# A change to a kernel

A Trainium2 kernel in raw Bass. Each change is traced through the code before it is run; then its result is given, and at the end why.

## The inputs

From the reference program:

~~~python
D_MODEL = 1024
BATCH = 1
SEQ = 1024
DEPTH = 1
DEC_BATCH = 8
DEC_SEQ = 4
PAST_LEN = 4096
PAGE_SIZE = 128
HEAD_DIM = 64
ATT_HEADS = 8
ATT_KV_HEADS = 2
ATT_REP = ATT_HEADS // ATT_KV_HEADS
CMP_BLOCK = 32
CMP_STRIDE = 16
CMP_HIDDEN = 64
SEL_BLOCK = 64
SEL_TOPN = 16
WINDOW = 512
SEL_Q_BLOCK = 64
WIN_Q_BLOCK = 128
N_BUCKETS = 32
MAX_DISTANCE = 128
SSD_HEADS = 8
SSD_HEAD_DIM = 64
SSD_GROUPS = 2
SSD_REP = SSD_HEADS // SSD_GROUPS
SSD_STATE = 64
SSD_CONV = 4
SSD_CHUNK = 128
D_ATT = ATT_HEADS * HEAD_DIM
D_SSD = SSD_HEADS * SSD_HEAD_DIM
D_MIX = D_ATT + D_SSD
D_KV = ATT_KV_HEADS * HEAD_DIM
D_CONV = D_SSD + 2 * SSD_GROUPS * SSD_STATE
D_FF = ((8 * D_MODEL // 3 + 255) // 256) * 256
OFF_KV = D_ATT
OFF_GATE = OFF_KV + 6 * D_KV
OFF_Z = OFF_GATE + 3 * ATT_HEADS
OFF_XBC = OFF_Z + D_SSD
OFF_DT = OFF_XBC + D_CONV
D_IN = OFF_DT + SSD_HEADS
RMS_EPS = 1e-6
SEL_FORCE = 1e30
kernel_name = 'hymba_nsa_ssd_step'
~~~

The reference program's inputs, by name, type and shape:

~~~text
x_prompt: float32 [1, 1024, 1024]
x_sample: float32 [8, 4, 1024]
cache_k_cmp: float32 [1, 320, 128, 2, 64]
cache_v_cmp: float32 [1, 320, 128, 2, 64]
cache_k_sel: float32 [1, 320, 128, 2, 64]
cache_v_sel: float32 [1, 320, 128, 2, 64]
cache_k_win: float32 [1, 8, 512, 2, 64]
cache_v_win: float32 [1, 8, 512, 2, 64]
state_conv: float32 [1, 8, 3, 768]
state_ssm: float32 [1, 8, 8, 64, 64]
page_table: int32 [8, 32]
norm_mix: float32 [1, 1024]
w_in: float32 [1, 1024, 2592]
q_norm: float32 [1, 64]
k_norm: float32 [1, 64]
cmp_pe: float32 [1, 2, 32, 64]
cmp_w1: float32 [1, 2, 32, 64, 64]
cmp_w2: float32 [1, 2, 64, 64]
rel_bias: float32 [32, 8]
conv_w: float32 [1, 4, 768]
conv_b: float32 [1, 768]
dt_bias: float32 [1, 8]
a_log: float32 [1, 8]
d_skip: float32 [1, 8]
ssd_norm: float32 [1, 512]
w_out: float32 [1, 1024, 1024]
norm_ffn: float32 [1, 1024]
w_gate: float32 [1, 1024, 2816]
w_up: float32 [1, 1024, 2816]
w_down: float32 [1, 2816, 1024]
~~~

## The kernel

This version passes the check below. Parts that the changes do not touch are left out, as marked.

~~~python
import math
from collections import deque, namedtuple
from contextlib import ExitStack, contextmanager
import numpy as np
import concourse.bass as bass
from concourse import mybir
from concourse.alu_op_type import AluOpType as ALU
ACT = mybir.ActivationFunctionType
AX = mybir.AxisListType
F32 = mybir.dt.float32
U32 = mybir.dt.uint32
I32 = mybir.dt.int32
P = 128
DM, SEQ, DB, DS, PAST, PAGE = 1024, 1024, 8, 4, 4096, 128
HD, NH, NG, REP = 64, 8, 2, 4
CSTRIDE, CHID, SELB, TOPN, WIN = 16, 64, 64, 15, 512
NBUCK, MAXDIST = 32, 128
DKV = NG * HD
DATT, DSSD, DCONV = NH * HD, 512, 768
# ... lines 20 to 27 left out
NT = SEQ // P
NS = DB * DS
KT = DM // P
TOK = SEQ + NS
# ... lines 32 to 35 left out
HI, LO = 0, 1
# ... lines 37 to 42 left out
    parts = {
        "ident": np.eye(P),
        "eps": np.full((P, 1), EPS),
        "ones": np.ones((P, P)),
        "tri": p[:, None] <= p[None, :],
        "far": np.where(p[None, :] > p[:, None], 0.0, NEG),
# ... lines 49 to 60 left out
    at, out = 0, []
# ... lines 62 to 73 left out
        half = NBUCK // 2
# ... lines 75 to 90 left out
def stage(nc, names):
    with ExitStack() as ctx:
        found = {}
        nums = []
        for name in names.split():
            count = 1
            if "*" in name:
                name, count = name.split("*")
            sems = [ctx.enter_context(nc.semaphore(f"{name}_{i}")) for i in range(int(count))]
            nums += [x.num for x in sems]
            found[name] = sems[0] if count == 1 else sems
        yield named(**found)
        with nc.Block() as block:
            @block.sync
            def _(sp):
                nums.sort()
                first = 0
                for i in range(1, len(nums) + 1):
                    if i == len(nums) or nums[i] != nums[i - 1] + 1:
                        sp.sem_clear(range(nums[first], nums[i - 1] + 1))
                        first = i
class Chain:
    def __init__(self, engine, sem):
        self.engine, self.sem, self.n = engine, sem, 0
    def __call__(self, instruction):
        self.n += 1
# ... lines 117 to 123 stand in the diff
W_RING, X_RING, EV_RING, RAW_RING = 3, 3, 3, 3
PIECE = TOK // 3
CONV, ROWS, ZGATE, NORM, SMALL = "conv", "rows", "z", "norm", "small"
def column_blocks():
# ... lines 128 to 132 left out
    out += [(NORM, 2, kv(2)), (NORM, 4, kv(4))]
    return out + [(NORM, 6 + r, [(r * HD, HD), (REP * HD + r * HD, HD)]) for r in range(REP)]
# ... lines 135 to 141 stand in the diff
    n = NT + 1
    rows = [P] * NT + [NS]
    blocks = column_blocks()
    kind = [x[0] for x in blocks]
# ... lines 146 to 148 left out
    by_act = [kind[b] == CONV for b, p in items]
    taken_before = [sum(1 for x in by_act[:i + 1] if x == by_act[i]) for i in range(N)]
    slot_of = {b: i % EV_RING for i, b in enumerate([b for b in range(len(blocks)) if kind[b] != NORM or blocks[b][1] < 6])}
    norms = [i for i, (b, p) in enumerate(items) if kind[b] == NORM]
    backs = [b for b in range(len(blocks)) if b in slot_of and kind[b] != CONV]
    back_groups = ((0, 4), (4, 8), (8, 9))
    back_at = {b: last_item[b] + (2 if kind[b] == NORM else 1) for b in backs}
# ... lines 156 to 158 left out
    CMP_BLOCKS = (6, 7)
    step = lambda kv, after: last_item[CMP_BLOCKS[kv]] + after
    SECOND_Q = blocks.index((NORM, 7, blocks[-3][2]))
    SOFTPLUS = back_at[kind.index(SMALL)] + 2
    KC_TURN = last_item[FIRST_NORM] + 1
    turn_at = {(0, 0): 3, (0, 1): 4, (1, 1): 5, (2, 0): 6, (2, 1): 7, (3, 1): 8}
    TA, TB, SUMS, SIDE = m.bank[4], m.bank[5], m.bank[6], m.bank[7]
    PROMPT_END = SEQ - 2 * PIECE
    a = Region(nc, m.att_end, m.end)
    ev = a("columns", [P, EV_RING, 3 + TOK])
    raw = a("w_in_raw", [P, RAW_RING, 4, P])
    u = a("u_parts_mix", [P, 2, KT, TOK], F32R)
    wp = a("w_in_parts", [P, W_RING, 2, KT, P], F32R)
    sq = a("squares", [P, 2, PIECE])
# ... lines 173 to 179 stand in the diff
    gains = d_("gains", [P, KT + 2])
    q_gain, k_gain = gains[:, KT:KT + 1], gains[:, KT + 1:KT + 2]
# ... lines 182 to 196 left out
    N_CMP = SEQ // CSTRIDE
# ... lines 198 to 208 left out
    tail = v_("conv_tail", [P, 6, 27])
    q_ = Region(nc, m.qT_start + 2 * SEQ * 4, m.kd_start)
# ... lines 211 to 216 stand in the diff
    dt_parts = [(slice(0, P), slice(0, NT)), (slice(0, NS), slice(NT, NT + 1))]
    raw_of = lambda q: raw_first[:, q, :, :] if q < RAW_RING else raw[:, q % RAW_RING, :, :]
# ... lines 219 to 228 left out
    FIRST_WIN = (SEQ - WIN) // P
    staged = [(b, i) for b in backs for i in range(3) if blocks[b][1] in (0, 1, 2, 4) and kind[b] != ZGATE and kind[b] != SMALL]
    n_stage = {x: k for k, x in enumerate(staged)}
    staged_dmas = [16 * sum(1 for y, (b, i) in enumerate(staged) if y % 2 == k and (blocks[b][1], i) != (4, 0)) for k in range(2)]
    n_back = {(b, i): k for k, (b, i) in enumerate([(b, i) for b in backs for i in range(3)])}
# ... lines 234 to 240 stand in the diff
            return s.first_landed[q] if q < RAW_RING else s.raw_landed[q % RAW_RING]
        def parted(engine, q):
# ... lines 243 to 246 left out
        def taken(engine, i):
            engine.wait_ge(s.taken_a if by_act[i] else s.taken_v, taken_before[i])
        def load_tables(sp):
# ... lines 250 to 254 left out
            sp.dma_start(state[:, :], io.state_conv.rearrange("o b k c -> (o b k) c")).then_inc(s.state_loaded, 16)
# ... lines 256 to 269 left out
        with nc.Block() as block:
            @block.sync
            def _(sp):
# ... lines 273 to 286 left out
                def store_back(b, i):
                    which = blocks[b][1]
                    lo, hi = back_groups[i]
# ... lines 290 to 300 left out
                    if which in (4, 5):
                        lo0, lo, hi = lo, max(lo, FIRST_WIN), hi
                        if hi <= lo:
                            return
                        dst = out_tiles(prompt_out[which])[:, lo - FIRST_WIN:hi - FIRST_WIN, :]
# ... lines 306 to 320 stand in the diff
                        sp.dma_start(flat(dst)[:, 0:WIN - DS, :], flat(old)[:, DS:WIN, :]).then_inc(s.kept, 16)
                def load_compression(kv, j):
# ... lines 323 to 343 left out
                for b in range(W_RING, len(blocks)):
# ... lines 345 to 352 left out
                    if b == 9:
                        sp.wait_ge(s.tail_taken, 2)
                        sp.dma_start(io.p_conv[0, 0, :, :], tail_rows[24:27, :]).then_inc(s.tail_stored, 16)
                        sp.dma_start(io.s_conv.rearrange("o b k c -> (o b k) c"), tail_rows[0:24, :]).then_inc(s.tail_stored, 16)
                        window_caches()
                    done = b - 4
# ... lines 359 to 377 stand in the diff
                                 ).then_inc(s.bias_loaded, 16)
                sp.wait_ge(s.taken_v, taken_before[last_item[SECOND_Q]])
                for q in range(2):
                    double_queries(sp, m, q, 0).then_inc(m.q_first, 16)
                    double_queries(sp, m, q, 0, 1).then_inc(m.q_first, 16)
                flat = lambda o: o.rearrange("o b t g d -> (o b) t (g d)")
                for dst, new in ((io.s_k_win, io.kw_new), (io.s_v_win, io.vw_new)):
                    sp.dma_start(flat(dst)[:, WIN - DS:WIN, :], new.rearrange("(b t) c -> b t c", b=DB)).then_inc(s.kept, 16)
                sp.wait_ge(s.tail_stored, 32)
# ... lines 387 to 389 left out
            def _(pe):
# ... lines 391 to 400 left out
                def product(i, k):
# ... lines 402 to 404 left out
                    if kind[b] == SMALL:
                        for part in (HI, LO):
                            mm = nc.tensor.matmul(bank[0:64, 0:PIECE], w[:, HI, 0:64], u[:, part, k, tokens(p)],
# ... lines 408 to 530 left out
            def _(act):
# ... lines 532 to 552 left out
                def take_conv(i):
# ... lines 554 to 570 left out
                    nc.scalar.activation(m.xc[:, b, 0:SEQ], ev[:, slot_of[b], 0:SEQ], ACT.Identity,
                                         bias=m.convb[:, b:b + 1], scale=m.convw[:, 0, b:b + 1])
# ... lines 573 to 580 left out
                def hide(kv):
                    act.wait_ge(s.added, kv + 1)
                    nc.scalar.activation(hid[:, kv, :, 0:N_CMP - 1], up[:, kv, :, 0:N_CMP - 1], ACT.Silu,
                                         bias=m.cmp_pre[:, kv:kv + 1]).then_inc(s.hidden_done, 1)
                def softplus():
# ... lines 586 to 588 left out
                    nc.scalar.activation(m.alog[:, :], m.alog[:, :], ACT.Exp).then_inc(s.head_decay, 1)
                    for rows_, tiles in dt_parts:
                        nc.scalar.activation(t2[rows_, tiles, :], t2[rows_, tiles, :], ACT.Ln,
                                             bias=c("one")[rows_, :]).then_inc(s.log_ready, 1)
                def square(i):
                    x_ = norms.index(i)
                    act.wait_ge(s.projected, i + 1)
# ... lines 596 to 601 stand in the diff
                    if x_ >= 2:
                        taken(act, norms[x_ - 2])
                    nc.scalar.activation(rs[:, x_ % 2, :], SUMS[:, 0:PIECE], ACT.Sqrt, scale=1.0 / HD, bias=c("eps")).then_inc(s.rooted, 1)
                def copy_back(b, i):
                    k = n_back[b, i]
                    lo, hi = back_groups[i]
# ... lines 608 to 656 left out
                for i, (b, p) in enumerate(items):
# ... lines 658 to 668 left out
                    if b == FIRST_NORM and p == 0:
                        nc.scalar.activation(st[:, 2:4], st[:, 0:2], ACT.Sqrt, scale=1.0 / HD,
                                             bias=c("eps")[0:N_CMP, :]).then_inc(s.kc_root, 1)
# ... lines 672 to 675 left out
                    for b2 in range(W_RING, len(blocks)):
                        if last_item[b2 - W_RING] == i:
                            w_hi(b2, 0)
                            w_hi(b2, 1)
# ... lines 680 to 685 stand in the diff
                        b2 = i - SOFTPLUS - 2
                        act.wait_ge(s.conv_done, 2 * (b2 + 1))
                        nc.scalar.activation(m.xc[:, b2, :], m.xc[:, b2, :], ACT.Silu).then_inc(s.silu_done, 1)
                roots(N - 1)
            @block.gpsimd
            def _(pool):
                def w_lo(b):
                    width = sum(y[1] for y in blocks[b][2])
                    for half in range(2):
# ... lines 695 to 699 left out
                        nc.gpsimd.tensor_tensor(low, raw_of(q)[:, :, 0:width],
                                                wp[:, b % W_RING, HI, 4 * half:4 * half + 4, 0:width].bitcast(F32),
                                                ALU.subtract).then_inc(s.w_ready, 1)
# ... lines 703 to 719 left out
            def _(dve):
# ... lines 721 to 801 left out
                def norm_kc():
                    dve.wait_ge(s.kc_root, 1)
                    dve.wait_ge(m.params_in, 16 * N_PARAMS)
# ... lines 805 to 809 left out
                def take_kc():
# ... lines 811 to 816 stand in the diff
                    for rows_, tiles in dt_parts:
# ... lines 818 to 894 left out
                for i, (b, p) in enumerate(items):
# ... lines 896 to 918 left out
                    if b == FIRST_NORM and p == 1:
# ... lines 920 to 925 stand in the diff
def place_compression(nc, m):
    sb = Region(nc, m.work_end, m.mix_start)
# ... lines 928 to 931 left out
def by_head_pair(ap):
# ... lines 933 to 939 stand in the diff
    xe = sb("x_to_end", [P, 2, DSSD])
    xes = sb("x_to_end_s", [NS, DSSD])
# ... lines 942 to 950 left out
    sums = sb("dta_sums", [P, 3, NT, 8])
# ... lines 952 to 962 left out
    XT, SIDE, SEG0, TURN, Y, YO, ST = 0, 1, 2, 4, 5, 6, 7
    rows = [NS] + [P] * NT
# ... lines 965 to 977 left out
    with stage(nc, "padded zeroed db_ready sums_ready sums_taken ex_ready s0_turned s0_taken cm_ready cpad_ready diag_ready bm_ready "
# ... lines 979 to 981 left out
        with nc.Block() as block:
# ... lines 983 to 1174 left out
            def _(dve):
# ... lines 1176 to 1266 left out
                def finish(i):
                    for g in range(NG):
                        part = out(i)[:, 256 * g:256 * (g + 1)]
# ... lines 1270 to 1297 left out
SUBS = PAGE // CSTRIDE
CW = CSTRIDE * DKV
# ... lines 1300 to 1321 stand in the diff
                [(WINB, t + 1 - win_tiles(t) + k, k * P, P) for k in range(win_tiles(t))] + [(CMP, 0, CC, cmp_keys(t))])
    def fills(u):
        x = tiles(u)
        return [x[i:i + 2] for i in range(0, len(x), 2)]
# ... lines 1326 to 1344 stand in the diff
            @block.sync
            def _(sp):
                def load_sample_compression():
                    for kv in range(2):
                        for j in range(2):
                            src = io.cmp_w1[0, kv, 16 * j:16 * (j + 1), :, :].rearrange("(q s) d h -> (s d) q h", s=2)
                            sp.dma_start(w.w1[:, kv, :, j, :], src).then_inc(s.cmp_loaded, 16)
                        sp.dma_start(w.w2[:, kv, :], io.cmp_w2[0, kv, :, :]).then_inc(s.cmp_loaded, 16)
                def gates_by_row():
                    sp.wait_ge(s.gates_out, 16)
                    for b in range(DB):
                        for g in range(NG):
                            src = bass.AP(io.gate_dram.tensor, b * DS * 3 * NH + g * 3 * REP, [[3 * NH, DS], [3, REP], [1, 3]])
                            p0 = (b % B4) * 32 + g * 16
                            sp.dma_start(m.gate_rows[p0:p0 + 16, b // B4, :], src).then_inc(s.gates_in, 16)
                def sample_bias_tables(p0):
                    for q in range(DS):
                        sp.dma_start(m.srow[p0 + q * REP:p0 + (q + 1) * REP, :],
                                     bass.AP(m.bias_dram.tensor, (p0 // 16) % NG * REP * BCOPIES * BIASW + 127 - q,
                                             [[BCOPIES * BIASW, REP], [1, 132]])).then_inc(s.tables, 16)
# ... lines 1365 to 1389 stand in the diff
                sp.wait_ge(s.gates_in, 16 * DB * NG)
                sp.wait_ge(s.cmp_loaded, 16 * 6)
            @block.tensor
# ... lines 1393 to 1419 stand in the diff
                    F = first_fill[v] + f
                    if F >= 3:
                        copied(pe, F - 3)
                    for k, (br, _, col, width) in enumerate(fills(v)[f]):
                        pe.wait_ge(s.scaled, 2 * v + (1 if br == SEL else 2))
# ... lines 1425 to 1428 left out
                    x.then_inc(s.turned, 1)
                def weigh(v, f):
# ... lines 1431 to 1446 stand in the diff
                            scores(u, i)
# ... lines 1448 to 1465 stand in the diff
                    parts.append((dst[0:widths[-1], whole, :, :], src[0:widths[-1], whole, :, :]))
# ... lines 1467 to 1475 stand in the diff
                    t, g, rp = units[u]
                    n, branch, r = 4 * u + i, i // 2, i % 2
# ... lines 1478 to 1489 stand in the diff
                    x.then_inc(s.exp_done, 1)
                for u in range(U + BEHIND):
                    for i in range(4):
                        if u >= BEHIND:
                            for f in share(u - BEHIND, i):
                                if by_act[first_fill[u - BEHIND] + f]:
                                    copy(act, u - BEHIND, f)
                        if u < U:
# ... lines 1498 to 1504 stand in the diff
                    for r in range(2):
                        p = psel[:, u % RING_P, r, 0:(t + 1) * P]
                        x = nc.gpsimd.tensor_scalar(p, p, scale[:, u, r, SEL:SEL + 1], gate(r, SEL), ALU.mult, ALU.mult)
                    x.then_inc(s.scaled, 1)
                    pool.wait_ge(s.rated, 2 * u + 2)
# ... lines 1510 to 1512 left out
                    x.then_inc(s.scaled, 1)
            @block.vector
            def _(dve):
                chain = Chain(dve, s.dve_c)
                def add_bias(u, i):
# ... lines 1518 to 1538 stand in the diff
                    return chain(x)
                def prepare(u, i):
                    t, g, rp = units[u]
# ... lines 1542 to 1552 stand in the diff
                                                    ALU.min)
                    x.then_inc(s.prepared, 1)
                def rate(u, part):
                    dve.wait_ge(s.exp_done, 4 * u + 2 * part + 2)
                    brs = slice(SEL, SEL + 1) if part == 0 else slice(CMP, WINB + 1, WINB - CMP)
                    sc = scale[:, u, :, brs]
                    chain(nc.vector.tensor_scalar(sc, sums[:, u, :, brs], 1e-30, None, ALU.max))
                    nc.vector.reciprocal(sc, sc).then_inc(s.rated, 1)
                def take_o(v):
# ... lines 1562 to 1586 stand in the diff
HW_ = CSTRIDE * DKV // 2
def sample_order():
    comp = lambda u, qs=range(8): [("comp", u, q) for q in qs]
    keys = lambda hb, js=range(8): [("keys", hb, j, b) for j in js for b in range(B4)]
# ... lines 1591 to 1593 left out
    fills = []
# ... lines 1595 to 1632 left out
    at = {fill: f for f, fill in enumerate(order)}
# ... lines 1634 to 1640 left out
        kind = order[f][0]
# ... lines 1642 to 1819 left out
                def weigh(f, hb, i):
                    copied(pe, f)
                    if hb and i == 0:
                        pe.wait_ge(s.o_ready, 1)
                    if i < 8 and i % 2 == 0:
                        for b in range(B4):
                            chunk_here(pe, ("values", hb, i // 4, i % 4 // 2, b))
                    if i == 8:
                        pe.wait_ge(s.masked, hb + 1)
                        pe.wait_ge(s.win_v_in, 48 * (hb + 1))
                    pt = w.fill[:, f % SLOTS, :].rearrange("p (k q) -> p k q", k=4)
                    for k in range(4):
                        n = 4 * i + k
                        rows = P if n < 38 else DS
                        bank, col = (7, 0) if n < 32 or n == 39 else (6, 0) if n < 34 else (6, P)
                        for b in range(B4):
                            mm = nc.tensor.matmul(m.bank[bank][32 * b:32 * b + 32, col:col + P],
                                                  pt[0:rows, k, 32 * b:32 * b + 32], value(hb, b, n),
                                                  start=n in (0, 32, 34), stop=n in (39, 33, 38))
                    mm.then_inc(s.used, 1)
# ... lines 1840 to 2107 left out
    sb = Region(nc, m.sample_end, m.work_end)
# ... lines 2109 to 2111 left out
    w.fill = sb("turned", [P, SLOTS, 512])
# ... lines 2113 to 2132 left out
    w.rows = sb("half_rows", [P, 2, 2 * DB], U32)
# ... lines 2134 to 2149 left out
    raw = nc.alloc_sbuf_tensor_at("w_out_raw", [P, KT, DM], F32, offset=m.base_end)
# ... lines 2151 to 2157 left out
    rows = [P] * NT + [NS]
# ... lines 2159 to 2313 left out
FT = DFF // P
QUARTER = TOK // 4
PRODUCTS = (1, 3, 5, 4, 2, 6, 7)
# ... lines 2317 to 2334 left out
        for part in (HI, LO):
# ... lines 2336 to 2339 left out
    for k, (i, part) in enumerate(rest):
# ... lines 2341 to 2357 left out
    raw = [m.gate_raw, up_raw]
    wp, w_whole = {}, {}
    for n in range(14):
        region = mid if n < 11 else top
# ... lines 2362 to 2368 left out
    pairs = FT // 2
    last = pairs - 1
    banks = ({1: 0, 3: 1, 5: 2, 4: 3, 2: 4, 6: 5, 7: 6}, {1: 7, 3: 2, 5: 0, 4: 3, 2: 1, 6: 4, 7: 5})
    needs = ({1: 10, 3: 11, 5: 14, 4: 13, 2: 15, 6: 16, 7: 8}, {1: 3, 3: 10, 5: 11, 4: 13, 2: 14, 6: 11, 7: 15})
    bank = lambda tg, i: m.bank[banks[tg][i]][:, 0:QUARTER]
# ... lines 2374 to 2595 left out
def stage_ffn_down(nc, io, m):
    NC, GR, RG, RR = 512, 2, 4, G_RING
    NGR = FT // GR
    N = 2 * NGR
    sb = Region(nc, m.w_down_at, m.end)
# ... lines 2601 to 2767 left out
class Region:
    def __init__(self, nc, start, end):
        self.nc, self.at, self.end = nc, start, end
    def __call__(self, name, shape, dtype=F32):
        size = int(np.prod(shape[1:])) * (2 if dtype == mybir.dt.bfloat16 else 4)
        t = self.nc.alloc_sbuf_tensor_at(name, list(shape), dtype, offset=self.at)
        self.at += -(-size // 32) * 32
        assert self.at <= self.end, (name, self.at, self.end)
        return t
class Memory:
    def __init__(self, nc):
        self.psum = nc.alloc_psum_tensor("banks", [P, 8 * 512], F32)
        self.bank = [self.psum[:, i * 512:(i + 1) * 512] for i in range(8)]
        start, end = -(-nc.sbuf_base // 32) * 32, nc.sbuf_usable_end // 32 * 32
        self.base_start = start
        sb = Region(nc, start, end)
# ... lines 2784 to 2791 left out
        self.rows = sb("rows", [P, 2 * DB], U32)
# ... lines 2793 to 2800 left out
        self.kwTs = sb("kwTs", [P, NS])
# ... lines 2802 to 2808 stand in the diff
        self.z_start = sb.at
        self.z = sb("z", [P, NT + 1, DSSD])
        self.z_end = sb.at
        self.xc = sb("conv_out", [P, 6, TOK])
# ... lines 2813 to 2819 stand in the diff
        self.att_end = sb.at
# ... lines 2821 to 2828 stand in the diff
        return self.consts[:, a:b]
# ... lines 2830 to 2836 stand in the diff
            m.g_stored, m.g_landed, m.w_landed = several("g_stored", 2), several("g_landed", G_RING), several("w_landed", FT)
# ... lines 2838 to 2874 left out
~~~

## The check

Each version is built for the chip and then run in the instruction-level simulator with its race detector on. The run must end, and the outputs must be finite and agree with the reference within bounds. A version can fail by a data race, a semaphore race, a deadlock, NaN or inf, wrong values, a read of memory that it has not written, or a refusal by the build. The simulator fills memory that was never written with NaN and refuses most reads of bytes that still belong to an earlier tile. The race detector takes semaphore waits and drains, with what follows from them, as order. Queue order serves between TensorE's matmuls and transposes, except in the row-tile case below; on another engine it does not order a compute instruction's write after an earlier compute instruction's read, whatever the distance. It also counts as data races, when nothing orders them, two engines on one PSUM bank and 32-partition quadrant, reads included; two matmuls from different row tiles of one tiling mode into one bank and quadrant; and two Pool instructions in which different Q7 cores both read or both write the same 16 partitions, the cores being counted from each operand's start partition. A wait on an engine's compute instruction covers its earlier compute instructions. Most reads of SBUF or PSUM bytes last written under another tensor's name are refused, padding included.

## Change 1, to the kernel above

~~~diff
--- before.py
+++ after.py
@@ -117,7 +117,7 @@
         instruction.then_inc(self.sem, 1)
         self.engine.wait_ge(self.sem, self.n)
         return instruction
-Q_SLOTS = 4
+Q_RAW, Q_UNITS = 2, 4
 BCOPIES = 16
 T_ORDER = (1, 3, 5, 7, 6, 4, 2, 0)
 Q_PAIRS = [(t, g) for t in T_ORDER for g in range(NG)]
@@ -135,7 +135,7 @@
 def double_queries(sp, m, n, rp, half=0):
     t, g = Q_PAIRS[n]
     heads = slice(2 * rp, 2 * rp + 2)
-    return sp.dma_start(m.qd[64 * half:64 * half + 64, n % Q_SLOTS, heads, :],
+    return sp.dma_start(m.qd[64 * half:64 * half + 64, n % Q_RAW, heads, :],
                         m.qT[64 * g:64 * g + 64, heads, t * P:(t + 1) * P])
 def stage_project(nc, io, m):
     c = m.c
@@ -173,7 +173,7 @@
     rs = a("head_rstd", [P, 2, PIECE])
     early = Region(nc, m.att_end, m.end)
     m.bias = early("bias", [P, NH, 256])
-    m.qd = early("q_twice", [P, Q_SLOTS, REP, P])
+    m.qd = early("q_twice", [P, Q_RAW, REP, P])
     m.prompt_att_start = early.at
     d_ = Region(nc, m.sample_end, m.z_start)
     ss = d_("x_stats", [P, 8])
@@ -211,6 +211,7 @@
     first = Region(nc, m.qT_start, m.qT_start + 2 * SEQ * 4)
     raw_first = first("w_in_first", [P, RAW_RING, 4, P])
     kc = first("kc_tok", [N_CMP, DKV])
+    low_kc = first("kc_low", [P, NG, N_CMP])
     st = first("kc_stats", [N_CMP, 4])
     t1 = first("dt_low", [P, NT + 1, 8])
     t2 = first("dt_exp", [P, NT + 1, 8])
@@ -234,7 +235,7 @@
     with stage(nc, "x_loaded*3 raw_landed*3 first_landed*3 w_first w_hi w_ready x_root x_scaled x_turned u_whole u_hi u_ready projected taken_a "
                    "taken_v squared summed rooted turned_back copied_back stored*2 stored_v kept consts_in rest_in gains_in gains_turned gains_ready warmed pages_in "
                    "filled bias_mm bias_row bias_stored page_float page_row padded tapped conv_done silu_done "
-                   "state_loaded state_turned state_taken tail_kept tail_turned tail_taken tail_stored keys_done small_folded "
+                   "state_loaded state_turned state_taken tail_kept tail_turned tail_taken tail_stored keys_done keys_hi keys_split small_folded "
                    "w1_loaded w2_loaded pe_loaded pe_put cmp_summed shifted added hidden_done projected_cmp taken_cmp kc_stats "
                    "kc_root kc_normed kc_turned low_ready log_ready head_decay bias_loaded act_c dve_c") as s:
         def landed(q):
@@ -306,15 +307,6 @@
                     else:
                         dst = out_tiles(prompt_out[which])[:, lo:hi, :]
                     sp.dma_start(dst, src[:, lo:hi, :] if which in (3, 5) else stage_rows[:, 0:hi - lo, :]).then_inc(sem, 16)
-                def double_keys(br, b):
-                    sp.wait_ge(s.keys_done, br + 1)
-                    if br == 0:
-                        sp.wait_ge(s.cmp_summed, 2)
-                    src = ev[:, slot_of[b], 3:3 + SEQ]
-                    for g in range(NG):
-                        for half in range(2):
-                            sp.dma_start(m.kd[64 * half:64 * half + 64, br, g, :], src[64 * g:64 * g + 64, :]
-                                         ).then_inc(m.keys_in, 16)
                 def window_caches():
                     flat = lambda o: o.rearrange("o b t g d -> (o b) t (g d)")
                     for dst, old in ((io.s_k_win, io.cache_k_win), (io.s_v_win, io.cache_v_win)):
@@ -359,19 +351,15 @@
                     if done in slot_of and kind[done] in (ROWS, NORM):
                         for i in range(3):
                             store_back(done, i)
-                    if kind[done] == NORM and done in slot_of:
-                        double_keys(blocks[done][1] // 2 - 1, done)
                 for done in range(len(blocks) - 4, len(blocks)):
                     if done in slot_of and kind[done] in (ROWS, NORM):
                         for i in range(3):
                             store_back(done, i)
-                    if kind[done] == NORM and done in slot_of:
-                        double_keys(blocks[done][1] // 2 - 1, done)
                 for k in range(2):
                     sp.wait_ge(s.stored[k], staged_dmas[k])
                 sp.wait_ge(s.stored_v, 16 * 5)
-                sp.wait_ge(m.keys_in, 16 * 8)
                 sp.wait_ge(s.bias_stored, 16)
+                sp.wait_ge(s.keys_split, 2 * 2)
                 for p0 in range(0, P, BCOPIES):
                     sp.dma_start(m.bias[p0:p0 + BCOPIES, :, :],
                                  bass.AP(m.bias_dram.tensor, 127 - p0, [[BIASW - 1, BCOPIES], [BCOPIES * BIASW, NH], [1, 256]])
@@ -596,6 +584,14 @@
                     if x_ >= 2:
                         act.wait_ge(s.summed, x_ - 1)
                     nc.scalar.activation(sq[:, x_ % 2, :], m.bank[i % 4][:, 0:PIECE], ACT.Square).then_inc(s.squared, 1)
+                def keys_hi(b):
+                    br, src = blocks[b][1] // 2 - 1, ev[:, slot_of[b], 3:3 + SEQ]
+                    act.wait_ge(s.keys_done, br + 1)
+                    if br == 0:
+                        act.wait_ge(s.cmp_summed, 2)
+                    nc.scalar.activation(m.kd[0:64, br, 0, :], src[0:64, :], ACT.Copy)
+                    nc.scalar.activation(m.kd[64:P, br, 1, :], src[64:P, :], ACT.Copy).then_inc(s.keys_hi, 1)
+                    nc.scalar.activation(m.kd[0:64, br, 1, :], src[64:P, :], ACT.Copy).then_inc(s.keys_split, 1)
                 def roots(i):
                     x_ = norms.index(i)
                     act.wait_ge(s.summed, x_ + 1)
@@ -680,6 +676,8 @@
                     for b2 in backs:
                         if back_at[b2] <= i < back_at[b2] + 3:
                             copy_back(b2, i - back_at[b2])
+                        if kind[b2] == NORM and i == back_at[b2] + 3:
+                            keys_hi(b2)
                     if i == SOFTPLUS:
                         softplus()
                     if SOFTPLUS + 2 <= i < SOFTPLUS + 8:
@@ -811,6 +809,16 @@
                     dve.wait_ge(s.kc_turned, 1)
                     nc.vector.tensor_copy(m.kcd[0:64, 0, :], SIDE[0:64, 0:N_CMP])
                     nc.vector.tensor_copy(m.kcd[0:64, 1, :], SIDE[64:P, 0:N_CMP])
+                    nc.vector.tensor_copy(m.kcd[64:P, 0, :], SIDE[0:64, 0:N_CMP])
+                    chain(nc.vector.tensor_copy(m.kcd[64:P, 1, :], SIDE[64:P, 0:N_CMP]))
+                    nc.vector.tensor_copy(low_kc[64:P, 0, :], SIDE[0:64, 0:N_CMP])
+                    chain(nc.vector.tensor_copy(low_kc[64:P, 1, :], SIDE[64:P, 0:N_CMP]))
+                    nc.vector.tensor_tensor(m.kcd[64:P, :, :], low_kc[64:P, :, :], m.kcd[64:P, :, :].bitcast(F32), ALU.subtract)
+                def keys_lo(b):
+                    br, src = blocks[b][1] // 2 - 1, ev[:, slot_of[b], 3:3 + SEQ]
+                    dve.wait_ge(s.keys_hi, br + 1)
+                    nc.vector.tensor_tensor(m.kd[64:P, br, 0, :], src[0:64, :], m.kd[0:64, br, 0, :].bitcast(F32), ALU.subtract)
+                    nc.vector.tensor_tensor(m.kd[64:P, br, 1, :], src[64:P, :], m.kd[64:P, br, 1, :].bitcast(F32), ALU.subtract).then_inc(s.keys_split, 1)
                 def low_steps():
                     dve.wait_ge(s.copied_back, n_back[kind.index(SMALL), 2] + 1)
                     dve.wait_ge(m.params_in, 16 * N_PARAMS)
@@ -920,6 +928,9 @@
                         norm_kc()
                     if i == KC_TURN + 1:
                         take_kc()
+                    for b2 in backs:
+                        if kind[b2] == NORM and i == back_at[b2] + 3:
+                            keys_lo(b2)
                     if i - 1 in norms:
                         normed(i - 1)
                 normed(N - 1)
@@ -933,7 +944,7 @@
     return ap.rearrange("o b (i h) p n -> (h p) (o b) i n", h=2)
 def stage_ssd(nc, io, m):
     c = m.c
-    sb = Region(nc, m.qT_start, m.work_end - 2048)
+    sb = Region(nc, m.qT_start, m.work_end)
     td = sb("dt_steps", [P, 2, 8, P])
     seg = sb("seg", [P, 2, 8, P])
     xdt = sb("xdt", [P, 2, DSSD])
@@ -1300,22 +1311,29 @@
 def stage_prompt_attention(nc, io, m):
     c = m.c
     assert SEQ // SELB <= 16
-    sb = Region(nc, m.prompt_att_start, m.work_end - 2048)
+    sb = Region(nc, m.prompt_att_start, m.work_end)
     BEHIND, RING_P = 2, 3
     psel = sb("p_sel", [P, RING_P, 2, SEQ])
     pwc = sb("p_win_cmp", [P, RING_P, 2, 704])
-    SLOTS_P = 4
-    pt = sb("p_T", [P, SLOTS_P, 2, 2, P])
+    SLOTS_P = 8
+    pt = sb("p_T", [P, 4, 2, 2, P])
+    qs = sb("q_parts", [P, Q_UNITS, 2, 2, P], F32R)
     U = NT * NG * 2
     negmax = sb("neg_max", [P, U, 2, 3])
     sums = sb("row_sums", [P, U, 2, 3])
     scale = sb("row_scale", [P, U, 2, 3])
-    QS, qd, pairs = Q_SLOTS, m.qd, Q_PAIRS
+    qd, pairs = m.qd, Q_PAIRS
     CMP, SEL, WINB = 0, 1, 2
     CC = 640
     units = [(t, g, rp) for t, g in pairs for rp in range(2)]
     win_tiles = lambda t: min(t, 4) + 1
     cmp_keys = lambda t: 8 * t + 7
+    keys_of = lambda t, branch: (t + 1) * P if branch == 0 else win_tiles(t) * P
+    def pt_slot(F):
+        x = F % SLOTS_P
+        if x < 4:
+            return pt[:, x, :, :, :]
+        return m.mix[:, 2 * (x - 4):2 * (x - 4) + 2, 3 * 256:DM].rearrange("p k (r q) -> p k r q", r=2)
     def tiles(u):
         t = units[u][0]
         return ([(SEL, k, k * P, P) for k in range(t + 1)] +
@@ -1326,19 +1344,36 @@
     first_fill = [0]
     for u in range(U):
         first_fill.append(first_fill[-1] + len(fills(u)))
-    LAG = 2
+    LAG, TOGETHER_P, O_SLOTS = 2, 4, 4
     by_act = [True for F in range(first_fill[-1])]
     copies_before = [sum(1 for x in by_act[:F + 1] if x == by_act[F]) for F in range(first_fill[-1])]
     def share(u, i):
         n = len(fills(u))
         return range(n * i // 4, n * (i + 1) // 4)
     def halves(n):
-        return [(0, n // 2), (n // 2, n)]
+        return [(0, n)] if n <= 512 else [(0, n // 2), (n // 2, n)]
+    def cmp_at(n, t):
+        return 1024 * (n % 2) + (512 if keys_of(t, 1) <= 512 else 384)
+    def near(n, keys):
+        a = max(0, keys - 256)
+        lo = halves(keys)[-1][0]
+        at = 1024 * (n % 2) + 512 * (len(halves(keys)) - 1) - lo
+        return slice(at + a, at + keys), slice(256 - keys + a, 256)
+    weighed_at, turned_at, pending = {}, {}, deque()
+    for u in range(U + BEHIND):
+        for i in range(4):
+            for f in share(u - BEHIND, i) if u >= BEHIND else ():
+                pending.append((u - BEHIND, f))
+            weighed_at[u, i] = []
+            if len(pending) >= LAG + TOGETHER_P or (u, i) == (U + BEHIND - 1, 3):
+                while len(pending) > (LAG if (u, i) != (U + BEHIND - 1, 3) else 0):
+                    weighed_at[u, i].append(pending.popleft())
+    ends_at = {step: [v for v, f in weighed_at[step] if f == len(fills(v)) - 1] for step in weighed_at}
     def head(u, r):
         t, g, rp = units[u]
         return g * REP + 2 * rp + r
     w = place_compression(nc, m)
-    with stage(nc, "gates_out gates_in tables cmp_loaded q_second q_third q_loaded*4 scored prepared exp_done rated scaled turned copied_v copied_a weighted o_taken dve_c") as s:
+    with stage(nc, "gates_out gates_in tables cmp_loaded q_second q_loaded*2 q_split scored prepared exp_done rated scaled turned copied_v copied_a weighted o_taken dve_c pool_c") as s:
         def copied(engine, F):
             engine.wait_ge(s.copied_a if by_act[F] else s.copied_v, copies_before[F])
         with nc.Block() as block:
@@ -1365,25 +1400,21 @@
                 for half in range(2):
                     for q in range(2):
                         double_queries(sp, m, q, 1, half).then_inc(s.q_second, 16)
-                for rp in range(2):
-                    for half in range(2):
-                        for q in range(2, QS):
-                            double_queries(sp, m, q, rp, half).then_inc(s.q_third, 16)
                 sp.dma_start(io.gate_dram, m.gates[0:NS, NT, :]).then_inc(s.gates_out, 16)
-                for n, (t, g) in list(enumerate(pairs))[QS:]:
-                    sp.wait_ge(s.scored, 8 * (n - QS + 1))
-                    if n == QS + 1:
+                for n, (t, g) in list(enumerate(pairs))[Q_RAW:]:
+                    sp.wait_ge(s.q_split, 2 * (n - Q_RAW + 1))
+                    if n == 5:
                         gates_by_row()
-                    if n == QS + 2:
+                    if n == 6:
                         load_sample_compression()
-                    if n == QS + 3:
+                    if n == 7:
                         for i in range(4):
                             sp.dma_start(m.hin[:, :, i % 2, i // 2, :], by_head_pair(io.state_ssm)[:, :, i, :]
                                          ).then_inc(m.ssm_loaded, 16)
-                        sp.dma_start(m.ssdn[:, :], bass.AP(io.ssd_norm.tensor, 0, [[0, P], [1, DSSD]])).then_inc(m.ssm_loaded, 16)
+                        sp.dma_start(m.ssdn, bass.AP(io.ssd_norm.tensor, 0, [[0, P], [1, DSSD]])).then_inc(m.ssm_loaded, 16)
                     for half in range(2):
-                        sp.dma_start(qd[64 * half:64 * half + 64, n % QS, :, :], m.qT[64 * g:64 * g + 64, :, t * P:(t + 1) * P]
-                                     ).then_inc(s.q_loaded[n % QS], 16)
+                        sp.dma_start(qd[64 * half:64 * half + 64, n % Q_RAW, :, :], m.qT[64 * g:64 * g + 64, :, t * P:(t + 1) * P]
+                                     ).then_inc(s.q_loaded[n % Q_RAW], 16)
                 for p0 in range(0, P, 16):
                     sample_bias_tables(p0)
                 sp.wait_ge(s.tables, 16 * 32)
@@ -1393,27 +1424,20 @@
             def _(pe):
                 def scores(u, i):
                     t, g, rp = units[u]
-                    n, branch, r = 4 * u + i, i // 2, 2 * rp + i % 2
-                    q = qd[:, (u // 2) % QS, r, :]
-                    if i == 0 and u == 0:
-                        pe.wait_ge(m.q_first, 16 * 4)
-                    if i == 0 and u == 1:
-                        pe.wait_ge(s.q_second, 16 * 4)
-                    if i == 0 and u == 4:
-                        pe.wait_ge(s.q_third, 16 * 8)
-                    if u // 2 >= QS:
-                        pe.wait_ge(s.q_loaded[(u // 2) % QS], 32 * (u // 2 // QS))
+                    n, branch = 4 * u + i, i // 2
+                    pe.wait_ge(s.q_split, u + 1)
                     if n >= 2:
                         pe.wait_ge(s.exp_done, n - 1)
-                    keys = (t + 1) * P if branch == 0 else win_tiles(t) * P
+                    keys = keys_of(t, branch)
                     lo = (t + 1) * P - keys
-                    for h, (a, b) in enumerate(halves(keys)):
-                        rows = slice(64 * h, 64 * h + 64)
-                        mm = nc.tensor.matmul(m.bank[2 * (n % 2) + h][:, 0:b - a], q[rows, :],
-                                              m.kd[rows, branch, g, lo + a:lo + b], start=True, stop=True)
+                    parts = [(m.bank[2 * (n % 2) + h][:, 0:b - a], m.kd[:, branch, g, lo + a:lo + b])
+                             for h, (a, b) in enumerate(halves(keys))]
                     if branch == 1:
-                        mm = nc.tensor.matmul(m.bank[2 * (n % 2)][:, 384:384 + cmp_keys(t)], q[0:64, :],
-                                              m.kcd[0:64, g, 0:cmp_keys(t)], start=True, stop=True)
+                        at = cmp_at(n, t)
+                        parts.append((m.psum[:, at:at + cmp_keys(t) + 1], m.kcd[:, g, 0:cmp_keys(t) + 1]))
+                    for out, k in parts:
+                        for part in (HI, LO):
+                            mm = nc.tensor.matmul(out, qs[:, u % Q_UNITS, part, i % 2, :], k, start=part == HI, stop=part == LO)
                     mm.then_inc(s.scored, 1)
                 def turn(v, f):
                     t, g, rp = units[v]
@@ -1431,16 +1455,16 @@
                     t, g, rp = units[v]
                     F = first_fill[v] + f
                     copied(pe, F)
-                    if f == 0 and v >= 1:
-                        pe.wait_ge(s.o_taken, v)
+                    if f == 0 and v >= O_SLOTS:
+                        pe.wait_ge(s.o_taken, v - O_SLOTS + 1)
+                    at = v % O_SLOTS * P
                     for k, (br, kt, col, width) in enumerate(fills(v)[f]):
                         x = (m.vc[0:width, g * HD:(g + 1) * HD] if br == CMP else
                              m.v[:, kt, 0 if br == SEL else 1, g * HD:(g + 1) * HD])
                         for r in range(2):
-                            mm = nc.tensor.matmul(m.bank[7][64 * r:64 * r + 64, 0:P], x, pt[0:width, F % SLOTS_P, k, r, :],
+                            mm = nc.tensor.matmul(m.bank[7][64 * r:64 * r + 64, at:at + P], x, pt_slot(F)[0:width, k, r, :],
                                                   start=(br == SEL and kt == 0), stop=(br == CMP))
                     mm.then_inc(s.weighted, 1)
-                behind = deque()
                 for u in range(U + BEHIND):
                     for i in range(4):
                         if u < U:
@@ -1448,18 +1472,15 @@
                         if u >= BEHIND:
                             for f in share(u - BEHIND, i):
                                 turn(u - BEHIND, f)
-                                behind.append((u - BEHIND, f))
-                                if len(behind) > LAG:
-                                    weigh(*behind.popleft())
-                while behind:
-                    weigh(*behind.popleft())
+                        for v, f in weighed_at[u, i]:
+                            weigh(v, f)
             def copy(engine, v, f):
                 F = first_fill[v] + f
                 engine.wait_ge(s.turned, F + 1)
                 if F >= SLOTS_P:
                     engine.wait_ge(s.weighted, F - SLOTS_P + 1)
                 widths = [x[3] for x in fills(v)[f]]
-                dst, src = pt[:, F % SLOTS_P, :, :, :], m.bank[4 + F % 3][:, :].rearrange("p (k r q) -> p k r q", k=2, r=2)
+                dst, src = pt_slot(F), m.bank[4 + F % 3][:, :].rearrange("p (k r q) -> p k r q", k=2, r=2)
                 whole = sum(1 for x in widths if x == P)
                 parts = [(dst[:, 0:whole, :, :], src[:, 0:whole, :, :])] if whole else []
                 if whole < len(widths):
@@ -1467,9 +1488,9 @@
                 for to, have in parts:
                     x = nc.scalar.activation(to, have, ACT.Copy) if by_act[F] else nc.vector.tensor_copy(to, have)
                 x.then_inc(s.copied_a if by_act[F] else s.copied_v, 1)
-            def region(i, n, width, at=0):
-                half = width // 2
-                return m.psum[:, 1024 * (n % 2):1024 * (n % 2) + 1024].rearrange("p (h k) -> p h k", h=2)[:, :, 0:half]
+            def region(n, keys):
+                parts = len(halves(keys))
+                return m.psum[:, 1024 * (n % 2):1024 * (n % 2) + 512 * parts].rearrange("p (h k) -> p h k", h=parts)[:, :, 0:keys // parts]
             @block.scalar
             def _(act):
                 def exps(u, i):
@@ -1478,12 +1499,12 @@
                     act.wait_ge(s.prepared, n + 1)
                     if u >= RING_P:
                         act.wait_ge(s.turned, first_fill[u - RING_P + 1])
-                    keys = (t + 1) * P if branch == 0 else win_tiles(t) * P
+                    keys = keys_of(t, branch)
                     br, dst = (SEL, psel) if branch == 0 else (WINB, pwc)
-                    x = nc.scalar.activation(dst[:, u % RING_P, r, 0:keys].rearrange("p (h k) -> p h k", h=2), region(i, n, keys),
-                                             ACT.Exp, bias=negmax[:, u, r, br:br + 1], accum_out=sums[:, u, r, br:br + 1])
+                    x = nc.scalar.activation(dst[:, u % RING_P, r, 0:keys].rearrange("p (h k) -> p h k", h=len(halves(keys))),
+                                             region(n, keys), ACT.Exp, bias=negmax[:, u, r, br:br + 1], accum_out=sums[:, u, r, br:br + 1])
                     if branch == 1:
-                        at = 1024 * (n % 2) + 384
+                        at = cmp_at(n, t)
                         x = nc.scalar.activation(pwc[:, u % RING_P, r, CC:CC + cmp_keys(t)], m.psum[:, at:at + cmp_keys(t)],
                                                  ACT.Exp, bias=negmax[:, u, r, CMP:CMP + 1],
                                                  accum_out=sums[:, u, r, CMP:CMP + 1])
@@ -1498,7 +1519,26 @@
                             exps(u, i)
             @block.gpsimd
             def _(pool):
+                chain = Chain(pool, s.pool_c)
+                def split_queries(u):
+                    n, rp = divmod(u, 2)
+                    if n >= Q_RAW:
+                        pool.wait_ge(s.q_loaded[n % Q_RAW], 32 * (n // Q_RAW))
+                    elif rp == 0:
+                        pool.wait_ge(m.q_first, 16 * 4)
+                    else:
+                        pool.wait_ge(s.q_second, 16 * 4)
+                    if u >= Q_UNITS:
+                        pool.wait_ge(s.scored, 4 * (u - Q_UNITS + 1))
+                    raw, part = qd[:, n % Q_RAW, 2 * rp:2 * rp + 2, :], qs[:, u % Q_UNITS, :, :, :]
+                    chain(nc.gpsimd.tensor_copy(part[:, HI, :, :], raw))
+                    nc.gpsimd.tensor_tensor(part[:, LO, :, :], raw, part[:, HI, :, :].bitcast(F32),
+                                            ALU.subtract).then_inc(s.q_split, 1)
+                for u in range(3):
+                    split_queries(u)
                 for u in range(U):
+                    if u + 3 < U:
+                        split_queries(u + 3)
                     t, g, rp = units[u]
                     gate = lambda r, br: m.gates[:, t, 3 * head(u, r) + br:3 * head(u, r) + br + 1]
                     pool.wait_ge(s.rated, 2 * u + 1)
@@ -1518,21 +1558,15 @@
                     t, g, rp = units[u]
                     n, branch = 4 * u + i, i // 2
                     bias = m.bias[:, head(u, i % 2), :]
-                    keys = (t + 1) * P if branch == 0 else win_tiles(t) * P
-                    half = keys // 2
-                    parts = []
-                    a = max(0, keys - 256)
-                    for h, (lo, hi) in enumerate(halves(keys)):
-                        b0, b1 = max(a, lo), hi
-                        if b1 > b0:
-                            at = 1024 * (n % 2) + 512 * h - lo
-                            parts.append((m.psum[:, at + b0:at + b1], bias[:, 256 - keys + b0:256 - keys + b1]))
+                    keys = keys_of(t, branch)
+                    x, y = near(n, keys)
+                    parts = [(m.psum[:, x], bias[:, y])]
                     if branch == 1:
                         if t >= 4:
                             parts.append((m.psum[:, 1024 * (n % 2):1024 * (n % 2) + P], c("far")))
                         first = max(0, 8 * t - 9)
                         col = 159 + 16 * (first - 8 * t)
-                        at = 1024 * (n % 2) + 384
+                        at = cmp_at(n, t)
                         parts.append((m.psum[:, at + first:at + cmp_keys(t)], bias[:, col:256:16]))
                     for k, (x, table) in enumerate(parts):
                         x = nc.vector.tensor_tensor(x, x, table, ALU.add)
@@ -1542,11 +1576,11 @@
                     n, branch, r = 4 * u + i, i // 2, i % 2
                     dve.wait_ge(s.scored, n + 1)
                     add_bias(u, i)
-                    keys = (t + 1) * P if branch == 0 else win_tiles(t) * P
+                    keys = keys_of(t, branch)
                     br = SEL if branch == 0 else WINB
-                    x = nc.vector.tensor_reduce(negmax[:, u, r, br:br + 1], region(i, n, keys), AX.XY, ALU.max, negate=True)
+                    x = nc.vector.tensor_reduce(negmax[:, u, r, br:br + 1], region(n, keys), AX.XY, ALU.max, negate=True)
                     if branch == 1:
-                        at = 1024 * (n % 2) + 384
+                        at = cmp_at(n, t)
                         chain(nc.vector.tensor_reduce(negmax[:, u, r, CMP:CMP + 1], m.psum[:, at:at + cmp_keys(t)], AX.X,
                                                       ALU.max, negate=True))
                         x = nc.vector.tensor_scalar(negmax[:, u, r, CMP:CMP + 1], negmax[:, u, r, CMP:CMP + 1], 1e29, None,
@@ -1562,25 +1596,26 @@
                     t, g, rp = units[v]
                     dve.wait_ge(s.weighted, first_fill[v + 1])
                     k = 2 * g + rp
-                    nc.vector.tensor_copy(m.mix[:, t, k * P:(k + 1) * P], m.bank[7][:, 0:P]).then_inc(s.o_taken, 1)
-                taken = 0
+                    at = v % O_SLOTS * P
+                    nc.vector.tensor_copy(m.mix[:, t, k * P:(k + 1) * P], m.bank[7][:, at:at + P]).then_inc(s.o_taken, 1)
+                ended = []
                 for u in range(U + BEHIND):
                     for i in range(4):
                         if u < U:
                             prepare(u, i)
                         if u >= BEHIND:
                             for f in share(u - BEHIND, i):
-                                F = first_fill[u - BEHIND] + f
-                                if not by_act[F]:
+                                if not by_act[first_fill[u - BEHIND] + f]:
                                     copy(dve, u - BEHIND, f)
-                                if F - LAG + 1 == first_fill[taken + 1]:
-                                    take_o(taken)
-                                    taken += 1
                         if i == 0 and 1 <= u <= U:
                             rate(u - 1, 1)
                         if i == 2 and u < U:
                             rate(u, 0)
-                take_o(U - 1)
+                        for v in ended:
+                            take_o(v)
+                        ended = ends_at[u, i]
+                for v in ended:
+                    take_o(v)
 SCORES = PAST // SELB + 1
 RING = 12
 SLOTS = 8
@@ -2802,7 +2837,7 @@
         self.dt_start = sb.at
         self.dt = sb("dt", [P, NT + 1, 16])
         self.cmp_pre = sb("cmp_pe_sum", [CHID, 2])
-        self.kcd = sb("kc_twice", [P, NG, SEQ // CSTRIDE])
+        self.kcd = sb("kc_parts", [P, NG, SEQ // CSTRIDE], F32R)
         self.vc = sb("vc", [SEQ // CSTRIDE, DKV])
         self.sample_end = sb.at
         sb("projection_scalars", [P, 40])
@@ -2813,7 +2848,7 @@
         self.qT_start = sb.at
         self.qT = sb("qT", [P, REP, SEQ])
         self.kd_start = sb.at
-        self.kd = sb("keys_twice", [P, 2, NG, SEQ])
+        self.kd = sb("key_parts", [P, 2, NG, SEQ], F32R)
         self.kd_end = sb.at
         self.v_start = sb.at
         self.v = sb("v", [P, NT + 1, 2, DKV])
@@ -2821,8 +2856,8 @@
         self.end = end
         self.mix_start = end - (NT + 1) * DM * 4
         self.work_end = self.mix_start - 8960
-        self.ssdn = nc.alloc_sbuf_tensor_at("ssdn", [P, DSSD], F32, offset=self.work_end - 2048)
         self.mix = nc.alloc_sbuf_tensor_at("mix", [P, NT + 1, DM], F32, offset=self.mix_start)
+        self.ssdn = self.mix[:, NT, 0:DSSD]
         self.hin = self.mix[:, 0:DB, DATT:DATT + 4 * HD].rearrange("p b (i g d) -> p b i g d", i=2, g=NG)
     def c(self, name):
         a, b = CONST_COLS[name]
@@ -2830,7 +2865,7 @@
 def program(nc, io):
     m = Memory(nc)
     with (nc.semaphore("bias_in") as m.bias_in,
-          nc.semaphore("params_in") as m.params_in, nc.semaphore("gate_in") as m.gate_in, nc.semaphore("keys_in") as m.keys_in,
+          nc.semaphore("params_in") as m.params_in, nc.semaphore("gate_in") as m.gate_in,
           nc.semaphore("q_first") as m.q_first, nc.semaphore("ssm_loaded") as m.ssm_loaded):
         with ExitStack() as ctx:
             several = lambda name, n: [ctx.enter_context(nc.semaphore(f"{name}_{i}")) for i in range(n)]
~~~

### Trace

1. Hunks in order.
- `Q_RAW, Q_UNITS = 2, 4`: `m.qd` drops to 2 slots; `double_queries` indexes `n % Q_RAW`.
- New `low_kc` [P, NG, 64] in region `first`; new semaphores `keys_hi`, `keys_split`.
- `double_keys` and the `keys_in` waits go; SP waits `keys_split >= 4` before the bias loads.
- New ScalarE `keys_hi(b)` and VectorE `keys_lo(b)` write `m.kd` (now F32R) from `ev`; `take_kc` fills `m.kcd[64:P]`.
- SSD and attention regions reach `work_end`; `ssdn` moves into `m.mix[:, NT, 0:512]`.
- Attention: `qs` split on Pool (`q_split`, `pool_c`), K=128 score matmuls in HI/LO pairs, `halves`, `cmp_at`, `near`, `region` rewritten.
- `pt_slot` has 8 slots, four inside `m.mix`; bank 7 holds four output slots; `weighed_at` and `ends_at` batch `weigh` and `take_o`.

2. Operands of `keys_lo`. Both tensors are SBUF: `ev = a("columns", ...)` and `self.kd = sb("key_parts", ...)` come from `Region`, which calls `alloc_sbuf_tensor_at`.
- Line 1: `tensor_tensor(m.kd[64:P, br, 0, :], src[0:64, :], m.kd[0:64, br, 0, :].bitcast(F32), ...)`. Inputs start at partitions 0 and 0, output at 64.
- Line 2: inputs `src[64:P, :]` and `m.kd[64:P, br, 1, :]`, both at 64.
The Trainium skill, "VectorE: DVE Perf Modes", states that the back end refuses a `tensor_tensor` whose SBUF inputs start on different partitions; it compares inputs only. Both lines have matching starts, as does `take_kc`'s subtract (`low_kc[64:P]`, `m.kcd[64:P]`). Legal under that rule.

3. Who writes `m.kd`? Call the ScalarE copies A1 `kd[0:64, br, 0]`, A2 `kd[64:P, br, 1]` (increments `keys_hi`), A3 `kd[0:64, br, 1]` (increments `keys_split`). VectorE V1 reads A1's bytes and writes `kd[64:P, br, 0]`; V2 reads and overwrites A2's bytes. `dve.wait_ge(s.keys_hi, br + 1)` waits on A2 and so covers A1. A3 writes bytes neither V1 nor V2 touches. All four quarters get written: HI on partitions 0-63, LO on 64-127.

4. Is `keys_split` a semaphore race? It has two incrementers, A3 and V2, once per `br`: total 4. The only wait is `sp.wait_ge(s.keys_split, 2 * 2)`, the full total, so no subset of increments meets it.

5. Waits removed with `double_keys`: `keys_done >= br + 1` and `cmp_summed >= 2` reappear in `keys_hi`; VectorE inherits them through `keys_hi`. The `keys_in` wait becomes the `keys_split` wait. It stands before the bias DMAs, whose target `m.bias` comes from `early`, overlapping `ev` from `att_end`; the reads of `ev` by A1-A3, V1, V2 end first.
Is the `ev` slot reused? `backs` with kind NORM are the two key blocks, the last two entries of `slot_of`, since the query blocks have index 6 and up. No later block takes those slots. Four query blocks of 3 items follow, so `back_at + 3 = last_item + 5` is reached in both loops.

6. Can the new waits deadlock? VectorE at item `last_item+5` waits on ScalarE at the same item, before `normed(i - 1)`. Among ScalarE's printed waits up to there, `roots` needs `taken(norms[x_ - 2])`, an older `normed`; `keys_done` and `cmp_summed` come from earlier items. The incrementing lines of those two are left out.

7. `take_kc`. Reads of `SIDE` (bank 7, PSUM) are all VectorE, after `kc_turned`. The subtract reads `m.kcd[64:P]` and `low_kc[64:P]`; `chain(...)` on the last copy of each pair waits for it and covers the copy before. All 64 columns are written, so `m.kcd[:, g, 0:cmp_keys(t) + 1]` at t=7 reads 0:64 in bounds. Region `first` is 8192 bytes: 6144 + 512 + 512 + 32 + 288 + 288 = 7776 for the printed tensors. It fits.

8. Attention space. `psel` 24576, `pwc` 16896, `pt` 8192 unchanged; `qs` adds 4×2×2×128×4 = 8192. `qd` frees 2×2048 = 4096, the region end frees 2048: net +2048. The total cannot be formed from the printed lines.

9. Query path. Pool `split_queries(u)`: u=0,2 wait `q_first >= 64`; u=1,3 wait `q_second >= 64`; u=4 (n=2) waits `q_loaded[0] >= 32`; u=31 (n=15) waits `q_loaded[1] >= 224` = 7 loads × 32. SP for n=2 waits `q_split >= 2` (units 0,1 have read slot 0); n=15 waits 28, covering pair 13. Slot `qs[u % 4]` reuse: u=4 waits `scored >= 4`. All operands start at partition 0, and `chain` orders copy before subtract. PE waits `q_split >= u + 1`. Split u+3 needs `scored >= 4u`, units below u, already split; no cycle forms.

10. Score banks. n even owns banks 0-1, n odd 2-3, guarded by `exp_done >= n - 1`.
- t=1, window: keys 256 in bank 0, `cmp_at` 512, bank 1, width 16.
- t=7, window: keys 640, halves 320; `cmp_at` 384, columns 384:448 of bank 0, after the 0:320 group has finished its HI and LO pair. By the Trainium skill, "PSUM — Partial Sum Buffer", its start clears bits, not data.
- `near(0, 640)`: a=384, lo=320, at=192, slice 576:832, columns 64:320 of bank 1, bias 0:256. For 1024: at=0, 768:1024. For 128: 0:128 with bias 128:256. All match the keys.

11. Bank 7: can `weigh` on PE overlap `take_o` on VectorE? Different columns of one bank and quadrant still collide. Fills per unit: t=1 has 5 tiles, 3 fills; t=3 has 9 tiles, 5 fills. `first_fill` = 0, 3, 6, 9, 12, 17. Shares for 3 fills: i=0 none, then one each.
- u=2: pending F0-F2. u=3: F3, F4, then F5 at (3,3) makes 6; F0-F3 are weighed, `ends_at[3,3] = [0]`.
- u=4: F6, F7, F8, F9 is not yet in; pending {4,5} grows to 3, 4, 5 by (4,3). At (5,1) F9 makes 6; F4-F7 are weighed.
- VectorE runs `take_o(0)` at step (4,0), after `prepare(4, 0)`, waiting `weighted >= 3`.

Does it overlap `weigh` F3, which writes bank 7 columns 128:256? `prepare(4, 0)` waits `scored >= 17`, from `scores(4, 0)`, issued after F3's matmuls; a wait on that instruction covers PE's earlier ones. Ordered.
Against the next batch at (5,1): `scores(5, 1)`, n=21, waits `exp_done >= 20`, from `prepared >= 20`, `prepare(4, 3)`, after `take_o(0)`. Ordered.

12. Middle trip, t=7: 14 tiles, 7 fills, shares 1,2,2,2. Batches come at least two steps apart, since 4 new fills are needed. Batch at step n, `take_o` after `prepare(n+1)`, next batch at step n+2 after `scores(n+2)`, which waits `exp_done >= n+1`, i.e. `exps(n)`, needing only `prepare(n)`. That precedes `take_o`. Turns at n+1, n+2 wait on `scaled`, from `rate` of units two behind, issued earlier: `rate(u-1, 1)` at i=0 serves unit u-1, not u-2. `copied` comes from ScalarE, whose `exps(n+1)` waits `prepared` n+2, still before `take_o`. Copies for step n+2's turns follow `exps(n+1)`, not `exps(n+2)`. Nothing places `take_o` before the batch at n+2; even n+3 is the first gap `exp_done` closes. With 7 fills per four steps, gaps average 16/7, so gaps of two occur for t=5 to 7, and unit ends fall before some. `o_taken >= v - 3` covers only the unit four back. The tail steps (u ≥ U) also lack `scored` waits, but t=0 has few fills.

13. `pt_slot` in `m.mix[..., 768:1024]`: pending never exceeds 7 of 8 slots, and `copy` waits `weighted`. Columns differ from `take_o` (0:512) and `hin` (512:768).

14. Weighing. The project-stage changes close. Step 12 finds a VectorE read of bank 7 with no order against the next PE batch into the same bank and quadrants, which the detector counts regardless of columns. The forecast is a data race on PSUM bank 7; a space refusal from step 8 is the lesser possibility.

Verdict before the run: it fails with a data race (chance of passing: 14 in 100).

### Result

The version failed with a data race.

~~~text
PsumBankConflict: PSUM bank conflict (core 0): PE WRITE(banks) and the earlier DVE READ(banks) both use PSUM bank 7, partitions 0-31, and nothing orders them: the earlier instruction is DVE instruction #335 and engine PE is only synchronized with DVE instructions through #331.
Prior Instruction I-7707 : DVE TensorCopy wait:S[weighted_0]>=12 out=[dt.float32@mix_74_set+1408:[[9216, 128], [1, 128]]] in=[dt.float32@banks_set+3968:[[4096, 128], [1, 128]]]  update:S[o_taken_0]++1
Current Instruction I-3867 :  PE Matmult wait:S[o_taken_0]>=1 out=[dt.float32@banks_set+3584:[[4096, 64], [1, 128]]] in=[dt.float32@mix_74_set+768:[[9216, 128], [1, 128]], dt.float32@v_73_set:[[2304, 128], [1, 64]]] start_tensor_calc=True stop_tensor_calc=False tile_size=(128, 64) tile_position=(0, 0) 
~~~

## Trying a fix

Step 12 found this fault. DVE #335 is `take_o(3)`, reading bank 7 at 3968; the PE Matmult is `weigh(4, 0)`, writing 3584 with only `o_taken` >= 1. Batches (6,1) and (7,0) lie three steps apart, and step 12's argument covers that gap too.

~~~diff
--- before.py
+++ after.py
@@ -1370,4 +1370,11 @@
                     weighed_at[u, i].append(pending.popleft())
     ends_at = {step: [v for v, f in weighed_at[step] if f == len(fills(v)) - 1] for step in weighed_at}
+    taken_first, weighed_through = {}, {}
+    for step in weighed_at:
+        batch = weighed_at[step]
+        if batch:
+            taken_first[batch[0]] = len(weighed_through)
+            for v in ends_at[step]:
+                weighed_through[v] = first_fill[batch[-1][0]] + batch[-1][1] + 1
     def head(u, r):
         t, g, rp = units[u]
@@ -1456,6 +1463,6 @@
                     F = first_fill[v] + f
                     copied(pe, F)
-                    if f == 0 and v >= O_SLOTS:
-                        pe.wait_ge(s.o_taken, v - O_SLOTS + 1)
+                    if taken_first.get((v, f), 0):
+                        pe.wait_ge(s.o_taken, taken_first[v, f])
                     at = v % O_SLOTS * P
                     for k, (br, kt, col, width) in enumerate(fills(v)[f]):
@@ -1595,5 +1602,5 @@
                 def take_o(v):
                     t, g, rp = units[v]
-                    dve.wait_ge(s.weighted, first_fill[v + 1])
+                    dve.wait_ge(s.weighted, weighed_through[v])
                     k = 2 * g + rp
                     at = v % O_SLOTS * P
~~~

Each batch now waits for `take_o` of every unit ended in earlier batches; F12 waits for `o_taken` >= 4. Each `take_o` waits for its whole batch, which covers the tail without `prepare`. Four output slots still suffice, since a batch has at most 7 fills. VectorE reaches those reads without needing a later batch, so no deadlock is expected. Faults further on, in the SSD stage or the moved `ssdn`, remain the main risk. Chance of passing: 77 in 100.

The patched version passed the check.

The run confirms that the two orders together clear the check; it was not run on a chip. It does not test either hunk alone. The patch cures the fault and gives up the overlap of output reads with weighing in bank 7. The wait on `weighed_through` is for the tail: the batch at (32,1) ends units 27 and 28, and `take_o(27)` waited only for unit 27's fills while PE could still be weighing units 28 and 29 in bank 7. The cause's "step 12's argument covers that gap too" is false: step 12 called `n+3` "the first gap `exp_done` closes".

## Why change 1 failed

Step 12 had the pair of accesses right but held a gap of three steps safe. At (6,2) VectorE runs `prepare(6, 2)`, the two instructions of `rate(6, 0)`, then `take_o(2)` and `take_o(3)`. At (7,0) `scores(7, 0)` waits `exp_done >= 27`, which leads back only to the end of `prepare(6, 2)`, four instructions short of the second read. The slot wait covers `take_o(0)` alone.

The deciding rule is in the Trainium skill, "PSUM — Partial Sum Buffer": two engines on one bank and quadrant collide even at disjoint columns. The four column slots keep the values apart, not the accesses.

Before the change, `pe.wait_ge(s.o_taken, v)` held each unit until the previous one was read.

A chip would be harmed whenever the two accesses overlap: status 1004 and mostly wrong reads (not run).

The trace in hindsight. Step 12 decided it, yet it made three false statements, and the first of them placed the first case too late.
- "n+3 is the first gap `exp_done` closes": `scores(n+3)` waits `exp_done >= n+2`, which reaches only `prepare(n+1)`, before `take_o`. The first closed gap is n+4. The reported pair has a gap of three, n=25 to n=28.
- "gaps of two occur for t=5": t=5 has 12 tiles and 6 fills, with shares 1,2,1,2, so four fills take three steps.
- "gaps average 16/7": with shares 1,2,2,2 some batches take five fills, and the gaps run 3, 3, 2, so the average is 8/3. Gaps of two do occur there.

Step 12 also passed over the tail because "t=0 has few fills". The count of fills orders nothing: at (32,2) no `prepare` stands before `take_o(27)`, whose wait did not reach the rest of its batch.

Step 6 rested on left-out increments and step 8 on an unformed total. The build succeeded, which settles space; the patched version leaves those lines alone and passes.

To carry over. When a change splits one PSUM bank into column slots and loosens the producer's wait to "slot free", check every VectorE or ScalarE access to that bank, by bank and quadrant, against every matmul that may run beside it, in the same batch as well as in the next. Where an indirect semaphore chain is relied on, count it to the exact instruction it reaches.
